# A change to a kernel

A Trainium2 kernel in raw Bass. Each change is traced through the code before it is run; then its result is given, and at the end why.

## The inputs

From the reference program:

~~~python
D_MODEL = 1024
BATCH = 1
SEQ = 512
DEPTH = 2
GRID_W = 64
CTX_LEN = 256
N_MIXERS = 4
MIX_CONV = 0
MIX_POOL = 1
MIX_MLA = 2
MIX_CHUNK = 3
BRANCH = D_MODEL
EPS = 1e-6
CONV_WIDTH = 31
POOL_WINDOWS = (2, 4, 8, 16)
POOL_GROUP = BRANCH // len(POOL_WINDOWS)
MLA_HEADS = D_MODEL // 128
MLA_NOPE = 128
MLA_ROPE = 64
MLA_V = 128
MLA_Q_RANK = 3 * D_MODEL // 8
MLA_KV_RANK = D_MODEL // 4
MLA_KVC = MLA_KV_RANK + MLA_ROPE
MLA_SCALE = (MLA_NOPE + MLA_ROPE) ** -0.5
ROPE_THETA = 10000.0
Q_BLOCK = 128
CHUNK = 128
CHUNK_GROUPS = 8
CHUNK_GC = BRANCH // CHUNK_GROUPS
N_MIXERS_2 = 2
FOURIER_GROUPS = 4
FOURIER_GROUP_DIM = D_MODEL // FOURIER_GROUPS
RET_HEADS = 4
RET_QK_DIM = D_MODEL // RET_HEADS
RET_V_DIM = 2 * RET_QK_DIM
RET_CHUNK = 128
ROPE_BASE = 10000.0
D_FF = -(-8 * D_MODEL // (3 * 256)) * 256
_drawn_inputs = setup_inputs
def setup_inputs(seed=0):
    out = dict(first_inputs(seed))
    for name, value in second_inputs(seed + 1).items():
        if name != "x":
            out[name + "_2"] = value
    return out
def setup_inputs(seed=0):
    import zlib
    import numpy as np
    out = dict(_drawn_inputs(seed))
    spreads = {}
    factors = {'norm_g': 3.66,
     'b_mod': 6.531,
     'cv_db': 8.0,
     'cv_ln_g': 8.0,
     'cv_ln_b': 24.666,
     'pl_scale': 6.11,
     'b_ada_2': 3.622,
     'norm_mix_g_2': 56.96,
     'norm_ffn_g_2': 7.585,
     'final_norm_g_2': 7.746,
     'b_ada_final_2': 4.284}
    for name, (base, spread) in spreads.items():
        noise = np.random.default_rng([zlib.crc32(name.encode()), seed]).standard_normal(out[name].shape)
        drawn = base * np.exp(spread * noise) if base else spread * noise
        out[name] = jnp.asarray(drawn.astype(out[name].dtype))
    for name, factor in factors.items():
        out[name] = (out[name] * factor).astype(out[name].dtype)
    return out
~~~

## The kernel

This version passes the check below. Parts that the changes do not touch are left out, as marked.

~~~python
from contextlib import ExitStack
import numpy as np
import concourse.bass as bass
from concourse import mybir
F32 = mybir.dt.float32
F32R = mybir.dt.float32r
ALU = mybir.AluOpType
ACT = mybir.ActivationFunctionType
P = 128
T = 512
D = 1024
DC = D // P
EPS = 1e-6
TAPS = 31
HALO = TAPS // 2
ROW = T + 2 * HALO
# ... lines 17 to 21 left out
DK = D // HEADS
DV = 2 * DK
# ... lines 24 to 27 left out
UNIT = 1024
# ... lines 29 to 32 left out
V_BIAS = V_C + 2 * DC
V_GAIN = V_BIAS + MOD_COLS
V_DW = V_GAIN + 7 * DC
V_DB = V_DW + TAPS * DC
V_LNG = V_DB + DC
V_LNB = V_LNG + DC
# ... lines 39 to 45 stand in the diff
G_START = 4
FIRST_PLACES = 10
BY_VECTOR = 2
def due(j, first):
    upto = lambda j: 0 if j < first else min(j + 1, 2 * (j - first + 1))
    return range(upto(j - 1), upto(j))
# ... lines 52 to 59 left out
def head_order(of):
    out = []
    for h in range(HEADS):
        out += [of("qk", h), of("v", h), of("sc", h)]
        if 0 < h < HEADS - 1:
            out.append(of("ro", h - 1))
        out += [of("g", h), of("av", h)]
    return out + [of("ro", HEADS - 2), of("ro", HEADS - 1)]
# ... lines 68 to 75 left out
R0, _ = starts(
    [("cv_ab", 16), ("cv_g", 8), ("cv_out", 8), ("pl_v", 8), ("pl_g", 8), ("pl_grp", 8), ("pl_out", 8),
     ("fr_1", 8), ("fr_2", 12), ("fr_out", 8)] + both_ffn(0, lambda n: 2 * n, 8)
    + head_order(lambda kind, h: (f"{kind}{h}", 8 if kind == "ro" else 4))
# ... lines 80 to 83 left out
Z0, _ = starts(
# ... lines 85 to 87 left out
ZH = Z0["q2"] - Z0["q1"]
# ... lines 89 to 95 left out
STATS = ["n0", "cv", "n1", "n2", "n3", "n4"] + [f"h{h}" for h in range(HEADS)] + ["n5", "n6"]
ST = {name: i for i, name in enumerate(STATS)}
# ... lines 98 to 103 left out
H0 = {n: DC * i for i, n in enumerate((0, 1, 3, 4, 5, 6))}
TW = T // 2 + 2
TAPS_FIRST = TAPS + 1 + 4 * TAPS
TAPS_LEFT = TAPS_FIRST + 2 * (TAPS - PE_TAPS)
def build_program(nc, t):
    with ExitStack() as ctx:
        sem = lambda name: ctx.enter_context(nc.semaphore(name))
        sb = lambda name, shape, dt=F32: ctx.enter_context(nc.sbuf_tensor(name, shape, dt))
        w_raw = sb("w_raw", [P, SLOTS, UNIT])
        w_hi = sb("w_hi", [P, SLOTS, UNIT], F32R)
        w_lo = sb("w_lo", [P, SLOTS, UNIT], F32R)
        x = sb("x", [P, DC, T])
        h_hi = sb("h_hi", [P, DC, T], F32R)
        h_lo = sb("h_lo", [P, DC, T], F32R)
        f_hi = sb("f_hi", [P, 8, T], F32R)
        sq = sb("sq", [P, T])
        ssum = sb("ssum", [P, T])
        diag = sb("diag", [P, T])
        rb = sb("rb", [P, T])
        ident = sb("ident", [P, P])
        ones = sb("ones", [P, P])
        vec = sb("vec", [P, V_COLS])
        c_1 = sb("c_1", [P, DC])
        c_2 = sb("c_2", [P, DC])
        mraw = sb("mraw", [P, MOD_COLS])
        mtmp = sb("mtmp", [P, SLOTS])
        mod = sb("mod", [P, MOD_COLS])
        aff = sb("aff", [P, DC])
        stdev = sb("stdev", [P, 4])
        rstd = sb("rstd", [P, 4])
        eps = sb("eps", [P, 1])
        spare = sb("spare", [P, 1])
        sign = sb("sign", [P, 2])
        sh = sb("sh", [P, DC, 2], F32R)
        sh_raw = sb("sh_raw", [P, 4 * GROUPS])
        sh_sum = sb("sh_sum", [P, 2 * GROUPS])
        def phase(*parts, above=8 * T):
            with ExitStack() as s:
                if above:
# ... lines 143 to 149 stand in the diff
            ("cv_acc", [P, DC, T], F32), ("cv_g", [P, DC, T], F32))
        _, m_buf, z_buf, s_buf, pl_v, pl_s, pl_cnt, pl_g = phase(
            ("under_pl", [P, SLOTS * UNIT], F32),
            ("m_buf", [P, 2, T], F32), ("z_buf", [P, 2, T], F32), ("s_buf", [P, 2, T], F32),
            ("pl_v", [P, 2, T + 2 * PAD], F32), ("pl_s", [P, 2, T + 2 * PAD], F32),
            ("pl_cnt", [P, len(WINDOWS), T], F32), ("pl_g", [P, DC, T], F32))
        first_place = lambda n: (
            mods_ring[:, n, :] if n < SLOTS else
            cv_acc[:].rearrange("p (s c) n -> p s (c n)", s=SLOTS)[:, n - SLOTS, :] if n < 2 * SLOTS else
            cv_y[:, (n - 2 * SLOTS + 2) * UNIT:(n - 2 * SLOTS + 3) * UNIT] if n < FIRST_PLACES else
# ... lines 160 to 162 left out
        _, _, fr_hi, fr_lo, ab_hi, ab_lo = phase(
# ... lines 164 to 166 left out
        yh, sg, _, rot, mask, qk_hi, qk_lo, v_hi, v_lo = phase(
# ... lines 168 to 170 left out
            ("v_hi", [P, 4, DV], F32R), ("v_lo", [P, 4, DV], F32R))
        table = lambda b: b[:].rearrange("p (s c) n -> p s (c n)", s=SLOTS)[:, :, 0:2 * TW]
        tab_hi, tab_lo = table(h_hi), table(h_lo)
        ps = lambda name: ctx.enter_context(nc.psum_tensor(name, [P, T], F32))
        bank = [ps(f"bank{b}") for b in range(SLOTS)]
        ps_stat, ps_bc = ps("ps_stat"), ps("ps_bc")
        fr_bank = bank + [ps_bc, ps_stat] + bank[2:]
        c_all = ctx.enter_context(nc.psum_tensor("c_all", [P, 2 * T], F32))
        raw_in = [sem(f"raw_in{s}") for s in range(SLOTS)]
        mods_in = [sem(f"mods_in{s}") for s in range(SLOTS)]
        first_in = [sem(f"first_in{n}") for n in range(FIRST_PLACES)]
        x_in = [sem(f"x_in{b}") for b in range(4)]
        vec_in, cnt_in, fr_in, rot_in, mask_in, y_out = (
            sem(n) for n in ("vec_in", "cnt_in", "fr_in", "rot_in", "mask_in", "y_out"))
        hi_done = sem("hi_done")
        lo_done = sem("lo_done")
        unit_used = sem("unit_used")
        tile_done = sem("tile_done")
        left = [sem(f"left_bank{b}") for b in range(SLOTS)]
        zeroed, const_ready, c_ready = sem("zeroed"), sem("const_ready"), sem("c_ready")
        msum_step, msum_copied = sem("msum_step"), sem("msum_copied")
        c_diag_ready, c_all_done = sem("c_diag_ready"), sem("c_all_done")
        first_sum, first_mod, x_sum = sem("first_sum"), sem("first_mod"), sem("x_sum")
        x_used, gain_ready = sem("x_used"), sem("gain_ready")
        rb_ready, xr_ready = sem("rb_ready"), sem("xr_ready")
        mod_step = sem("mod_step")
        sq_ready, sum_step, sq_used = sem("sq_ready"), sem("sum_step"), sem("sq_used")
        pair_sum = sem("pair_sum")
        pool_tap = sem("pool_tap")
        dg_in, pe_taps = sem("dg_in"), sem("pe_taps")
        product_ready = sem("product_ready")
        v_done = sem("v_done")
        stat_done, std_ready, rstd_ready, bc_done, mean_done, centered, scaled = (
            sem(n) for n in ("stat_done", "std_ready", "rstd_ready", "bc_done", "mean_done", "centered", "scaled"))
        m_ready, hh_ready, hl_ready = sem("m_ready"), sem("hh_ready"), sem("hl_ready")
        z_ready, zh_ready, zl_ready = sem("z_ready"), sem("zh_ready"), sem("zl_ready")
        halo_ready, y_ready, tap_done, ln_silu = sem("halo_ready"), sem("y_ready"), sem("tap_done"), sem("ln_silu")
# ... lines 208 to 213 stand in the diff
        def wait_unit(eng, name, n, i=0, per=SLOTS):
            eng.wait_ge(unit_used, per * i + (U0[name] + n + 1))
        def wait_left(eng, name, n, i=0, per=SLOTS):
            eng.wait_ge(left[n % SLOTS], (per // SLOTS) * i + ((R0[name] + n) // SLOTS + 1))
        def at(buf, i):
            return buf[:, i, :] if isinstance(i, int) else buf[:, bass.ds(i, 1), :].rearrange("p a n -> p (a n)")
        block = ctx.enter_context(nc.Block())
        @block.sync
        def _(sp):
            def four(name, a, first, width=UNIT, i=0, per_u=SLOTS, per_a=SLOTS, fresh=False):
                for s in range(SLOTS):
                    if not fresh:
                        sp.wait_ge(lo_done, per_u * i + (U0[name] + s + 1 - SLOTS))
                    src = a[bass.ds(per_a * i + (first + s), 1)].rearrange("a p n -> p (a n)")
                    sp.dma_start(w_raw[:, s, 0:width], src).then_inc(raw_in[s], 16)
# ... lines 229 to 231 left out
            def mods(g, i=0, per=1):
                for s in range(SLOTS):
                    if isinstance(g, int) and g == G_START:
                        sp.wait_ge(first_sum, FIRST_PLACES + s + 1)
                    else:
                        sp.wait_ge(msum_step, SLOTS * per * i + (SLOTS * (g - 1 - G_START) + s + 1))
                    src = t["w_mods"][bass.ds(SLOTS * per * i + (SLOTS * g + s), 1)].rearrange("a p n -> p (a n)")
                    sp.dma_start(mods_ring[:, s, :], src).then_inc(mods_in[s], 16)
            def first_blocks(a, b):
                for n in range(a, b):
                    if n >= FIRST_PLACES:
                        sp.wait_ge(first_sum, n - FIRST_PLACES + 1)
                    sp.dma_start(first_place(n), t["w_mods"][n]).then_inc(first_in[n % FIRST_PLACES], 16)
            sp.dma_start(vec[:], t["vectors"]).then_inc(vec_in, 16)
            for b in range(4):
                sp.dma_start(x[:, 2 * b:2 * b + 2, :], t["x_t"][:, 2 * b:2 * b + 2, :]).then_inc(x_in[b], 16)
            four("cv_ab", t["cv_ab"], 0, fresh=True)
            first_blocks(0, 2 * DC)
            four("cv_ab", t["cv_ab"], 0, i=1)
            mods(4)
# ... lines 252 to 257 stand in the diff
            four(later("cv_out", 0), t["cv_out"], 0)
            mods(6)
            four(later("cv_out", 1), t["cv_out"], SLOTS)
            mods(7)
            mods(8)
            mods(9)
            four(later("pl_v", 0), t["pl_v"], 0)
            sp.wait_ge(zl_ready, Z0["cv"] + DC)
            sp.dma_start(pl_cnt[:], t["pl_cnt"]).then_inc(cnt_in, 16)
            sp.dma_start(fr_raw, t["dft_feature"]).then_inc(fr_in, 16)
# ... lines 268 to 290 left out
            def ffn(layer, g):
                first_in = 0
                for p, n in enumerate(PARTS):
                    with sp.Fori(0, n // 2) as i:
# ... lines 295 to 301 left out
                    with sp.Fori(0, 2) as i:
# ... lines 303 to 310 left out
            def mask_load(h):
                sp.dma_start(mask[:], t["decay"][bass.ds(h, 1)].rearrange("a p n -> p (a n)")).then_inc(mask_in, 16)
            sp.wait_ge(zl_ready, Z0["f02"] + PARTS[2])
            sp.dma_start(rot[:], t["rotary"]).then_inc(rot_in, 16)
# ... lines 315 to 319 left out
            sp.wait_ge(zl_ready, Z0["p0"] + 4)
            mask_load(1)
            four("v1", t["ret"], 20)
            with sp.Fori(0, HEADS - 2) as h:
# ... lines 324 to 326 left out
                sp.wait_ge(zl_ready, ZH * h + (Z0["p1"] + 4))
# ... lines 328 to 330 left out
            for n in (HEADS - 2, HEADS - 1):
                four(f"ro{n}", t["ret"], 16 * n + 12)
            ffn(1, g)
            for c in range(DC):
                sp.wait_ge(out_ready, c + 1)
                sp.dma_start(t["y_t"][:, c, :], x[:, c, :]).then_inc(y_out, 16)
            sp.wait_ge(y_out, 16 * DC)
        @block.gpsimd
        def _(pool):
# ... lines 340 to 348 left out
            def lo_part(u, s):
                pool.wait_ge(hi_done, u + 1)
                pool.tensor_tensor(w_lo[:, s, :], w_raw[:, s, :], w_hi[:, s, :].bitcast(F32),
# ... lines 352 to 357 left out
            pool.wait_ge(hl_ready, DC)
            rows = cv_y[:].rearrange("p (c n) -> p c n", c=DC)
            pool.memset(rows[:, :, 0:HALO], 0.0)
            pool.memset(rows[:, :, HALO + T:ROW], 0.0).then_inc(halo_ready, 1)
# ... lines 362 to 413 left out
        def _(act):
            def refill(name, s, i=0, per=SLOTS):
                u = U0[name] + s + SLOTS
                if u >= N_UNITS:
                    return
                act.wait_ge(raw_in[u % SLOTS], 16 * (per // SLOTS) * i + 16 * (u // SLOTS + 1))
                act.wait_ge(unit_used, per * i + (u + 1 - SLOTS))
                act.activation(w_hi[:, u % SLOTS, :], w_raw[:, u % SLOTS, :], ACT.Copy).then_inc(hi_done, 1)
            def square(stat, c, src, i=0, per=0):
                if SS0[stat] + c:
                    act.wait_ge(sum_step, per * i + (SS0[stat] + c))
                if c == 0 and ST[stat]:
                    act.wait_ge(stat_done, i + ST[stat])
                act.activation(sq[:], src, ACT.Square).then_inc(sq_ready, 1)
            def load_table(function):
                act.activation(spare[:], eps[:], function)
            def std(stat, n):
                act.wait_ge(stat_done, stat + 1)
                act.wait_ge(const_ready, 1)
                act.activation(stdev[:], ps_stat[:, 0:4], ACT.Sqrt, bias=eps[:], scale=1.0 / n).then_inc(std_ready, 1)
            def norm(n):
                for c in range(DC):
                    act.wait_ge(m_ready, H0[n] + c + 1)
                    act.activation(h_hi[:, c, :], m_buf[:, c % 2, :], ACT.Identity,
                                   bias=mod[:, SHIFT[n] + c:SHIFT[n] + c + 1]).then_inc(hh_ready, 1)
            def hi(dst, q):
                act.activation(dst, z_buf[:, q, :], ACT.Copy).then_inc(zh_ready, 1)
# ... lines 441 to 479 left out
            def first_hi(u):
                act.wait_ge(raw_in[u], 16)
                act.activation(w_hi[:, u, :], w_raw[:, u, :], ACT.Copy).then_inc(hi_done, 1)
            def first_h(c):
                bias = mod[:, c:c + 1]
                if c < BY_VECTOR:
                    act.wait_ge(first_mod, 2 * c + 2)
                    act.wait_ge(m_ready, c + 1)
                    act.activation(h_hi[:, c, :], m_buf[:, c % 2, :], ACT.Identity, bias=bias).then_inc(hh_ready, 1)
# ... lines 489 to 492 left out
                act.wait_ge(hl_ready, max(c - 1, 1))
                act.activation(m[:], cv_g[:, c, :], ACT.Identity, bias=bias, scale=aff[:, c:c + 1]).then_inc(m_ready, 1)
                act.wait_ge(m_ready, c + 1)
                act.activation(h_hi[:, c, :], m[:], ACT.Copy).then_inc(hh_ready, 1)
# ... lines 497 to 507 left out
            def ab(i):
                for q in range(2):
# ... lines 510 to 512 left out
                    act.activation(cv_g[:, 2 * q, :], bank[2 * q][:], ACT.Copy).then_inc(left[2 * q], 1)
                    refill("cv_ab", 2 * q, i)
                    wait_unit(act, "cv_ab", 2 * q + 1, i)
                    act.activation(cv_g[:, 2 * q + 1, :], bank[2 * q + 1][:], ACT.Sigmoid).then_inc(left[2 * q + 1], 1)
# ... lines 517 to 528 left out
            def gate_tile(j):
                wait_unit(act, "cv_g", j)
                act.activation(cv_g[:, j, :], bank[j % SLOTS][:], ACT.Silu).then_inc(left[j % SLOTS], 1)
# ... lines 532 to 549 left out
            for c in range(DC + 1):
                if c in (2, 5):
                    gate_tile(SLOTS + 2 + c // 3)
                if c < DC:
                    act.wait_ge(scaled, c + 1)
# ... lines 555 to 562 left out
            for j in range(DC):
# ... lines 564 to 568 left out
                act.activation(pl_v[:, j % 2, PAD:PAD + T], bank[j % SLOTS][:], ACT.Copy).then_inc(left[j % SLOTS], 1)
# ... lines 570 to 572 left out
            for j in range(DC):
                wait_unit(act, "pl_g", j)
                act.activation(pl_g[:, j, :], bank[j % SLOTS][:], ACT.Silu).then_inc(left[j % SLOTS], 1)
# ... lines 576 to 590 left out
            act.wait_ge(rstd_ready, ST["n2"] + 1)
# ... lines 592 to 595 left out
            for k in range(GROUPS):
# ... lines 597 to 611 left out
                n = bank[(3 * k + 1) % SLOTS]
# ... lines 613 to 619 left out
                refill("fr_2", k)
            out("fr_out", "n3")
            std(ST["n3"], D)
            norm(3)
            def ffn(layer, stat):
                for p, n in enumerate(PARTS):
                    name = f"in{layer}{p}"
                    with act.Fori(0, n // 2) as i:
                        for q in range(2):
                            wait_unit(act, name, 2 * q, i)
                            act.wait_ge(left[2 * q + 1], i + R0[name] // SLOTS)
                            act.activation(s_buf[:, q, :], bank[2 * q][:], ACT.Silu).then_inc(left[2 * q], 1)
                            refill(name, 2 * q, i)
# ... lines 633 to 635 left out
                            refill(name, 2 * q + 1, i)
                    out(f"out{layer}{p}", stat if p == len(PARTS) - 1 else None)
            ffn(0, "n4")
            std(ST["n4"], D)
            norm(4)
            def v_and_scores(h, n, first_refill):
                for s in range(first_refill if n else 3, 3):
                    refill(f"v{n}", s, h, UH)
                for j in range(4):
                    if j < 3:
                        act.wait_ge(v_done, 3 * h + (3 * n + j + 1))
                    else:
                        for s in range(first_refill, 3 if n == 0 else first_refill):
                            refill(f"v{n}", s, h, UH)
                        wait_unit(act, f"v{n}", 3, h, UH)
                    act.activation(v_hi[:, j, :], bank[j][:], ACT.Copy).then_inc(vh_ready, 1)
                refill(f"v{n}", 3, h, UH)
# ... lines 653 to 655 left out
            def gate_silu(name, s, h=0):
                wait_unit(act, name, s, h, UH)
                act.activation(sg[:, s, :], bank[s][:], ACT.Silu).then_inc(left[s], 1)
                refill(name, s, h, UH)
            def copy_result(h, n):
                for j in range(4):
                    act.wait_ge(tile_done, 8 * h + (TD_HEAD + 8 * n + 4 + j + 1))
                    act.activation(yh[:, j, :], bank[j][:], ACT.Copy).then_inc(left[j], 1)
# ... lines 664 to 667 left out
            for s in range(SLOTS):
                refill("qk0", s)
# ... lines 670 to 673 left out
            def middle(h, n):
# ... lines 675 to 677 left out
                refill(f"qk{n + 1}", 0, h, UH)
                head_squares(h, n)
                refill(f"qk{n + 1}", 1, h, UH)
                for half in range(2):
# ... lines 682 to 684 left out
                    if half == 0:
                        refill(f"qk{n + 1}", 2, h, UH)
                        std(h + ST[f"h{n}"], DV)
                        refill(f"qk{n + 1}", 3, h, UH)
                refill(f"v{n + 1}", 0, h, UH)
                refill(f"v{n + 1}", 1, h, UH)
# ... lines 691 to 694 left out
            middle(0, 0)
            with act.Fori(0, HEADS - 2) as h:
                for s in range(SLOTS):
                    refill("ro0", s, h, UH)
                middle(h, 1)
            h = HEADS - 1
# ... lines 701 to 714 stand in the diff
            for j in range(DC):
                wait_left(act, name, j)
                square("n5", j, x[:, j, :])
                if j % 2:
                    refill(name, j // 2)
            std(ST["n5"], D)
            norm(5)
            ffn(1, "n6")
            std(ST["n6"], D)
            for c in range(DC):
                act.wait_ge(m_ready, H0[6] + c + 1)
# ... lines 726 to 728 left out
        def _(v):
# ... lines 730 to 759 left out
            def scaled_lo(dst_hi, dst_lo, stat, chunks):
                for c in chunks:
# ... lines 762 to 764 left out
            def inverse(stat):
                v.wait_ge(std_ready, stat + 1)
                v.reciprocal(rstd[:], stdev[:]).then_inc(rstd_ready, 1)
            def norm(n, stat, lo=True):
                if STATS[stat] not in AHEAD:
                    prepare(n)
                inverse(stat)
                v.wait_ge(aff_ready, n)
                v.wait_ge(bc_done, SPREAD[STATS[stat]] + 1)
                for c in range(DC + 1):
                    if c < DC:
                        if c >= 2:
                            v.wait_ge(hl_ready if lo else out_ready, (H0[n] if lo else 0) + c - 1)
                        v.scalar_tensor_tensor(m_buf[:, c % 2, :], x[:, c, :], aff[:, c:c + 1], ps_bc[:],
                                               ALU.mult, ALU.mult).then_inc(m_ready, 1)
                    if c and lo:
                        v.wait_ge(hh_ready, H0[n] + c)
                        v.scalar_tensor_tensor(h_lo[:, c - 1, :], m_buf[:, (c - 1) % 2, :],
                                               mod[:, SHIFT[n] + c - 1:SHIFT[n] + c],
                                               h_hi[:, c - 1, :].bitcast(F32), ALU.add,
                                               ALU.subtract).then_inc(hl_ready, 1)
# ... lines 786 to 804 left out
            def z_free(z, i=0, per=0):
                if not isinstance(i, int) or per * i + z >= 2:
                    v.wait_ge(zl_ready, per * i + (z - 1))
            def lo(dst, hi, z, q, i=0, per=0):
                v.wait_ge(zh_ready, per * i + (z + 1))
                v.tensor_tensor(dst, z_buf[:, q, :], hi, ALU.subtract).then_inc(zl_ready, 1)
            def out(name, n, stat, per_unit=1, g=None, upto=2, ahead=None, first=0, shift=None):
                for j in range(DC):
                    if g is not None and j < upto:
# ... lines 814 to 820 stand in the diff
                        add_square(stat, j)
                    if ahead is not None:
                        if j == first and shift:
                            shift_lo(int(stat[1]), shift)
                        scaled_lo(*ahead, stat, due(j, first))
            def first_sums(c):
# ... lines 827 to 836 left out
            def first_lo(c):
                v.wait_ge(hh_ready, c + 1)
                h = h_hi[:, c, :].bitcast(F32)
                if c < BY_VECTOR:
                    v.scalar_tensor_tensor(h_lo[:, c, :], m_buf[:, c % 2, :], mod[:, c:c + 1], h, ALU.add,
                                           ALU.subtract).then_inc(hl_ready, 1)
                else:
                    v.tensor_tensor(h_lo[:, c, :], (ps_stat, ps_bc)[c % 2][:], h, ALU.subtract).then_inc(hl_ready, 1)
# ... lines 845 to 855 left out
            inverse(ST["n0"])
# ... lines 857 to 869 left out
            def first_tap(q, c, k, bias=True):
                y, weight = cv_y[:, c * ROW + k:c * ROW + k + T], vec[:, V_DW + DC * k + c:V_DW + DC * k + c + 1]
# ... lines 872 to 876 left out
            def later_tap(q, c, k, out=None):
                if isinstance(k, int):
                    y, weight = cv_y[:, c * ROW + k:c * ROW + k + T], vec[:, V_DW + DC * k + c:V_DW + DC * k + c + 1]
                else:
                    y, weight = cv_y[:, bass.ds(k + c * ROW, T)], vec[:, bass.ds(DC * k + (V_DW + c), 1)]
# ... lines 882 to 896 left out
            for chunks in DVE_CHUNKS[1:]:
                first = PE_TAPS if chunks == DVE_CHUNKS[-1] else 0
                last = TAPS - 1
                v.wait_ge(y_ready, chunks[-1] + 1)
                for q, c in enumerate(chunks):
                    v.wait_ge(tap_done, done + (q - 1 if done > TAPS + 1 else 0))
                    first_tap(q, c, first)
                with v.Fori(first + 1, last) as k:
                    for q, c in enumerate(chunks):
                        v.wait_ge(tap_done, 2 * k + (done + q + 1 - 2 * (first + 1)))
                        later_tap(q, c, k)
                for q, c in enumerate(chunks):
# ... lines 909 to 912 left out
            v.wait_ge(pe_taps, 1)
            for q, c in enumerate(DVE_CHUNKS[-1]):
                v.wait_ge(tap_done, done + q - 1)
                v.tensor_tensor(cv_acc[:, c, :], bank[q][:], cv_acc[:, c, :], ALU.add).then_inc(tap_done, 1)
# ... lines 917 to 932 left out
            for c in range(DC + 2):
                if c < DC:
                    v.tensor_tensor(cv_acc[:, c, :], cv_acc[:, c, :], ps_bc[:], ALU.mult).then_inc(scaled, 1)
# ... lines 936 to 953 left out
            v.wait_ge(hh_ready, 2 * DC)
            v.wait_ge(hl_ready, 2 * DC)
# ... lines 956 to 1006 left out
            v.wait_ge(rstd_ready, ST["n2"] + 1)
# ... lines 1008 to 1020 left out
            for k in range(GROUPS):
                v.wait_ge(tile_done, 8 + 3 * k + 3)
                wait_left(v, "fr_2", 3 * k)
                for q in range(2):
                    z_free(Z0["fr"] + 2 * k + q)
                    done = (z_ready, left[(3 * k + 2) % SLOTS])[q]
                    both_halves(q, bank[(3 * k + 2) % SLOTS]).then_inc(done, 1)
# ... lines 1028 to 1085 left out
            def head_rest(h, n):
                for j in range(4):
                    v.wait_ge(vh_ready, 4 * h + (4 * n + j + 1))
                    v.tensor_tensor(v_lo[:, j, :], bank[j][:], v_hi[:, j, :].bitcast(F32),
                                    ALU.subtract).then_inc(left[j], 1)
                v.wait_ge(mask_in, 16 * h + 16 * (n + 1))
                for j in range(5):
                    if j < 4:
                        v.wait_ge(tile_done, 8 * h + (TD_HEAD + 8 * n + j + 1))
                        z_free(Z0[f"p{n}"] + j, h, ZH)
                        v.tensor_tensor(z_buf[:, j % 2, :], bank[j][:], mask[:, (3 - j) * P:(3 - j) * P + T],
                                        ALU.mult).then_inc(left[j], 1)
                    if j:
                        m = j - 1
                        lo(f_lo[:, 4 + m, :], f_hi[:, 4 + m, :].bitcast(F32), Z0[f"p{n}"] + m, m % 2, h, ZH)
            def head_add(h, n, tiles=range(DC)):
                for j in tiles:
                    wait_unit(v, f"ro{n}", j // 2, h, UH)
                    v.scalar_tensor_tensor(x[:, j, :], bank[j % SLOTS][:], gate(4, j), x[:, j, :],
                                           ALU.mult, ALU.add).then_inc(left[j % SLOTS], 1)
# ... lines 1106 to 1114 left out
            def head_center(h, n):
                v.wait_ge(mean_done, h + (n + 2))
                for j in range(4):
                    v.scalar_tensor_tensor(yh[:, j, :], ps_bc[:], -1.0 / DV, yh[:, j, :],
# ... lines 1119 to 1122 left out
            def head_gate(h, n):
                for j in range(4):
                    wait_left(v, f"g{n}", j, h, RH)
                    v.tensor_tensor(yh[:, j, :], yh[:, j, :], sg[:, j, :], ALU.mult).then_inc(scaled, 1)
            def head_result(h, n, y_hi, y_lo):
                z0 = Z0[f"y{n}"]
                v.wait_ge(bc_done, h + (SPREAD[f"h{n}"] + 1))
                for j in range(5):
                    if j < 4:
                        v.wait_ge(scaled, 4 * h + (DC + 4 * n + j + 1))
# ... lines 1133 to 1142 left out
            def middle(h, n):
# ... lines 1144 to 1147 left out
                inverse(h + ST[f"h{n}"])
# ... lines 1149 to 1153 left out
            with v.Fori(0, HEADS - 2) as h:
                head_add(h, 0)
                middle(h, 1)
            h = HEADS - 1
            head_sum(0, h)
            head_center(0, h)
# ... lines 1160 to 1170 stand in the diff
            norm(6, ST["n6"], lo=False)
        @block.tensor
        def _(pe):
            def three(out, w_h, w_l, m_h, m_l, start, stop):
                pe.matmul(out, w_h, m_h, start=start, stop=False)
                pe.matmul(out, w_h, m_l, start=False, stop=False)
# ... lines 1177 to 1182 left out
                pe.wait_ge(lo_done, per * i + (U0[name] + n + 1))
            def tile(s, k, a_hi, a_lo, chunks, offset=0):
                w = slice((offset + k) * P, (offset + k + 1) * P)
                return three(bank[s][:], w_hi[:, s, w], w_lo[:, s, w], a_hi[:, k, :], a_lo[:, k, :],
                             k == 0, k == chunks - 1)
            def four_tiles(name, first, a_hi, a_lo, chunks=DC, i=0, ready=None, together=SLOTS, upto=None):
# ... lines 1189 to 1213 stand in the diff
            def columns(src, start, stop):
                for j in range(4):
                    last = pe.matmul(ps_stat[:, j:j + 1], src[:, j * P:(j + 1) * P], ones[:, 0:1],
                                     start=start and j == 0, stop=stop and j == 3)
                return last
            def stat(name, i=0, per=0):
# ... lines 1220 to 1227 left out
                keep_busy(BUSY["std"], ps_bc)
# ... lines 1229 to 1237 left out
            def out(name, a_hi, a_lo, ready, together=SLOTS):
                four_tiles(name, 0, a_hi, a_lo, ready=ready, together=together)
                four_tiles(name, SLOTS, a_hi, a_lo)
# ... lines 1241 to 1251 left out
                columns((ssum, diag)[p % 2], p == 0, last).then_inc(stat_done if last else x_used, 1)
            pe.wait_ge(vec_in, 16)
            keep_busy(BUSY["std"], bank[0])
            spread(ST["n0"])
            keep_busy(BUSY["first norm"], bank[0])
            four_tiles("cv_ab", 0, h_hi, h_lo, ready=h_part(0), upto=DC - 2)
# ... lines 1258 to 1269 stand in the diff
            pe.wait_ge(tap_done, TAPS_FIRST)
            for c in (0, 2, 3, 4, 5, 1, 6, 7):
                if c == 1:
                    pe.wait_ge(pool_tap, TAPS)
                if c >= 6:
                    pe.wait_ge(tap_done, TAPS_LEFT + c - 5)
                last = pe.matmul(bank[2][:], ones[:], cv_acc[:, c, :], start=c == 0, stop=c == DC - 1)
# ... lines 1277 to 1280 left out
            between = {5: lambda: pair_columns(0), 8: lambda: pair_columns(1), 11: lambda: pair_columns(2),
                       14: lambda: pair_columns(3), 19: lambda: spread(ST["cv"])}
            for s in range(SLOTS):
# ... lines 1284 to 1287 left out
                for k in range(DC):
                    last = tile(s, k, h_hi, h_lo, DC)
                    if k == DC - 1:
                        last.then_inc(unit_used, 1)
                    if DC * s + k + 1 in between:
                        between[DC * s + k + 1]()
            out("cv_out", f_hi, f_lo, z_part("cv"), together=2)
            stat("n1")
            spread(ST["n1"])
            keep_busy(BUSY["norm"], ps_stat)
            for name in ("pl_v", "pl_g"):
                for b in range(2):
                    four_tiles(name, SLOTS * b, h_hi, h_lo, ready=h_part(1) if (name, b) == ("pl_v", 0) else None)
# ... lines 1301 to 1303 left out
            for k in range(GROUPS):
                unit_ready("pl_grp", k)
                for d in range(2):
                    bank_ready("pl_grp", 2 * k + d)
                    for c in range(2):
                        w = slice(c * GD + d * P, c * GD + (d + 1) * P)
                        pe.wait_ge(zl_ready, Z0["pv"] + 2 * k + c + 1)
                        last = three(bank[(2 * k + d) % SLOTS][:], w_hi[:, k, w], w_lo[:, k, w],
                                     f_hi[:, 2 * k + c, :], f_lo[:, 2 * k + c, :], c == 0, c == 1)
                last.then_inc(unit_used, 1)
            out("pl_out", h_hi, h_lo, z_part("pg"), together=2)
            pe.wait_ge(fr_const_lo, 1)
            pe.wait_ge(sh_lo, SH[2])
            for cols, at_ in ((slice(0, P), ps_bc[:, 0:2 * GROUPS]), (slice(P, P + 1), ps_bc[0:1, 2 * GROUPS:4 * GROUPS])):
                for c in range(2):
                    m = pe.matmul(at_, fr_hi[:, c, cols], sh[:, c::2, :], start=c == 0, stop=False)
                    if cols.start == c == 0:
                        m.then_inc(unit_used, SLOTS)
                    last = pe.matmul(at_, fr_lo[:, c, cols], sh[:, c::2, :], start=False, stop=c == 1)
            last.then_inc(sh_done, 1)
            for k in range(DC):
                pe.wait_ge(xa_lo, XA0["n2"] + k + 1)
                gg, c = k % 4 // 2, k % 2
                for tok in range(4):
# ... lines 1328 to 1332 left out
                    if k == 4 and tok == 1:
                        pe.wait_ge(std_ready, ST["n2"] + 1)
                    cols = slice(tok * P, (tok + 1) * P)
# ... lines 1336 to 1343 left out
            for k in range(GROUPS):
# ... lines 1345 to 1347 left out
                for part in range(3):
                    n = 3 * k + part
                    bank_ready("fr_2", n)
                    rows = bank[n % SLOTS][0:1, 0:TW] if part == 1 else bank[n % SLOTS][:, 0:TW]
                    c = k * GD + (0, P, P)[part]
                    cols = slice(c, c + 1) if part == 1 else slice(c, c + P)
                    for s in range(4):
                        slot, at_ = (2 if part == 2 else 0) + s // 2, slice((s % 2) * TW, (s % 2 + 1) * TW)
# ... lines 1356 to 1358 left out
            out("fr_out", f_hi, f_lo, z_part("fr"), together=2)
            stat("n3")
            spread(ST["n3"])
            keep_busy(BUSY["norm"], ps_stat)
            def ffn(layer, n):
                for p, chunks in enumerate(PARTS):
                    name = f"in{layer}{p}"
                    if p == 0:
                        four_tiles(name, 0, h_hi, h_lo, ready=h_part(n))
                    with pe.Fori(1 if p == 0 else 0, chunks // 2) as i:
                        four_tiles(name, 0, h_hi, h_lo, i=i)
                    four_tiles(f"out{layer}{p}", 0, f_hi, f_lo, chunks, ready=z_part(f"f{layer}{p}"),
                               together=2)
                    four_tiles(f"out{layer}{p}", SLOTS, f_hi, f_lo, chunks)
            ffn(0, 3)
            stat("n4")
            spread(ST["n4"])
            keep_busy(BUSY["norm"], ps_stat)
            SSH = SS0["h1"] - SS0["h0"]
            def qk_units(h, n, units):
                for s in units:
# ... lines 1380 to 1383 left out
                    last.then_inc(unit_used, 1)
            def v_units(h, n, units):
                for u in units:
                    unit_ready(f"v{n}", u, h, UH)
                    for tok in range(4):
                        if u == 0:
                            bank_ready(f"v{n}", tok, h, RH)
                        for kk in range(2):
                            k, cols = 2 * u + kk, slice(tok * P, (tok + 1) * P)
                            last = three(bank[tok][:], h_hi[:, k, cols], h_lo[:, k, cols],
                                         w_hi[:, u, kk * DV:(kk + 1) * DV], w_lo[:, u, kk * DV:(kk + 1) * DV],
# ... lines 1395 to 1397 left out
                    last.then_inc(unit_used, 1)
            def first_v():
                for toks, units in (((0, 1), (0, 1)), ((0, 1), (2, 3)), ((2,), range(SLOTS)), ((3,), range(SLOTS))):
                    for tok in toks:
                        if units[0] == 0:
                            bank_ready("v0", tok)
                        for u in units:
                            if tok == 0:
                                unit_ready("v0", u)
                            for k in (2 * u, 2 * u + 1):
                                cols, w = slice(tok * P, (tok + 1) * P), slice(k % 2 * DV, (k % 2 + 1) * DV)
                                last = three(bank[tok][:], h_hi[:, k, cols], h_lo[:, k, cols], w_hi[:, u, w],
                                             w_lo[:, u, w], k == 0, k == DC - 1)
                            if tok == 3:
                                last.then_inc(unit_used, 1)
                        if tok < 3 and units[-1] == SLOTS - 1:
                            last.then_inc(v_done, 1)
            def scores(h, n):
                z = Z0["qk0"] + 4 if n == 0 else Z0[f"k{n}"] + 2
                pe.wait_ge(zl_ready, ZH * h + z)
                for j in range(4):
                    bank_ready(f"sc{n}", j, h, RH)
                    cols = slice(j * P, (j + 1) * P)
                    for c in range(2):
                        last = three(bank[j][:], qk_hi[:, 2 + c, cols], qk_lo[:, 2 + c, cols],
                                     qk_hi[:, c, :], qk_lo[:, c, :], c == 0, c == 1)
                    last.then_inc(tile_done, 1)
            def project_unit(h, n, u, y_hi, y_lo, tiles=(0, 1)):
                unit_ready(f"ro{n}", u, h, UH)
                for d in tiles:
                    bank_ready(f"ro{n}", 2 * u + d, h, RH)
                    for k in range(4):
                        w = slice((4 * d + k) * P, (4 * d + k + 1) * P)
                        last = three(bank[(2 * u + d) % SLOTS][:], w_hi[:, u, w], w_lo[:, u, w], y_hi[:, k, :],
# ... lines 1432 to 1437 stand in the diff
                    return three(bank[(2 * u + d) % SLOTS][:], w_hi[:, u, w], w_lo[:, u, w], y_hi[:, k, :],
                                 y_lo[:, k, :], k == 0, k == 3)
                for k in range(4):
                    pe.wait_ge(zl_ready, ZH * h + (Z0[f"y{n}"] + k + 1))
                    for u in range(2):
                        if k == 0:
                            unit_ready(f"ro{n}", u, h, UH)
                        for d in range(2):
                            if k == 0:
                                bank_ready(f"ro{n}", 2 * u + d, h, RH)
                            last = share(u, d, k)
                        if k == 3:
                            last.then_inc(unit_used, 1)
                for u in range(2, SLOTS):
                    project_unit(h, n, u, y_hi, y_lo)
            def gate(h, n, units=range(SLOTS)):
                for s in units:
# ... lines 1455 to 1458 left out
                    last.then_inc(unit_used, 1)
            def result(h, n):
                pe.wait_ge(zl_ready, ZH * h + (Z0[f"p{n}"] + 4))
                for j in range(4):
                    bank_ready(f"av{n}", j, h, RH)
                    cols = slice(j * P, (j + 1) * P)
                    for s in range(4):
                        last = three(bank[j][:], v_hi[:, s, cols], v_lo[:, s, cols], f_hi[:, 4 + s, :],
                                     f_lo[:, 4 + s, :], s == 0, s == 3)
                    last.then_inc(tile_done, 1)
            four_tiles("qk0", 0, h_hi, h_lo, ready=h_part(4))
            first_v()
            scores(0, 0)
            def middle(h, n):
# ... lines 1473 to 1479 left out
                spread(h + ST[f"h{n}"])
# ... lines 1481 to 1489 left out
            third = lambda u, tiles=(0, 1): project_unit(0, h - 1, u, f_hi, f_lo, tiles)
# ... lines 1491 to 1496 left out
            spread(ST[f"h{h}"])
            third(3)
            for u in range(SLOTS):
                if u == 0:
                    unit_ready(f"ro{h}", 0)
                    for k in range(4):
                        pe.wait_ge(zl_ready, Z0[f"y{h}"] + k + 1)
                        for d in range(2):
                            if k == 0:
                                bank_ready(f"ro{h}", d)
# ... lines 1507 to 1515 stand in the diff
            ffn(1, 5)
            stat("n6")
            spread(ST["n6"])
TD_HEAD = 8 + 3 * GROUPS
def tiles_of(w):
    k, n = w.shape
    return w.reshape(k // P, P, n // P, P).transpose(2, 1, 0, 3).reshape(n // P, P, k)
def columns(v):
    return v.reshape(-1, P).T
def layout(a):
    out = {}
    out["x_t"] = a["x"][0].T.reshape(DC, P, T).transpose(1, 0, 2)
    gains = [a["norm_g"][0], a["norm_g"][1], a["norm_mix_g_2"][0], a["norm_ffn_g_2"][0],
             a["norm_mix_g_2"][1], a["norm_ffn_g_2"][1], a["final_norm_g_2"]]
    biases = [a["b_mod"].reshape(-1), a["b_ada_2"].reshape(-1), a["b_ada_final_2"]]
    out["vectors"] = np.concatenate(
        [columns(v) for v in [a["c"][0], a["c_2"][0], *biases, *gains, a["cv_dw"][0].reshape(-1), a["cv_db"][0],
                              a["cv_ln_g"][0], a["cv_ln_b"][0], a["pl_scale"][0]]], axis=1)
    mods = [w for w in (*a["w_mod"], *a["w_ada_2"], a["w_ada_final_2"])]
    w = np.concatenate(mods, axis=1).T.reshape(-1, P, D)
    first = w[:2 * DC].reshape(2, DC, P, D).transpose(1, 0, 2, 3).reshape(-1, P, D)
    out["w_mods"] = np.concatenate([first, w[2 * DC:]])
    cv = tiles_of(a["cv_w_in"][0])
    out["cv_ab"] = cv[:2 * DC].reshape(2, DC, P, D).transpose(1, 0, 2, 3).reshape(2 * DC, P, D)
    out["cv_g"] = cv[2 * DC:]
    taps = a["cv_dw"][0][:PE_TAPS].reshape(PE_TAPS, DC, P)
# ... lines 1542 to 1548 stand in the diff
    out["pl_grp"] = a["pl_w_grp"][0].reshape(GROUPS, 2, P, GD).transpose(0, 2, 1, 3).reshape(GROUPS, P, 2 * GD)
    out["pl_out"] = tiles_of(a["pl_w_out"][0])
    order = np.concatenate([np.r_[g * GD:g * GD + P, g * GD + P, g * GD + GD - 1:g * GD + P:-1]
                            for g in range(GROUPS)])
    out["fr_out"] = tiles_of(a["w_fourier_out_2"][0][order])
    for layer in range(2):
        gate_up = tiles_of(a["w_ffn_in_2"][layer])
        out[f"ff_in{layer}"] = gate_up.reshape(2, FC, P, D).transpose(1, 0, 2, 3).reshape(2 * FC, P, D)
# ... lines 1557 to 1561 left out
    for h in range(HEADS):
        q, k = (tiles_of(w_in[:, o + h * DK:o + (h + 1) * DK]) for o in (0, HEADS * DK))
        v = w_in[:, 2 * HEADS * DK + h * DV:2 * HEADS * DK + (h + 1) * DV]
        v = v.reshape(4, 2, P, DV).transpose(0, 2, 1, 3).reshape(4, P, 2 * DV)
        g0 = 2 * HEADS * DK + HEADS * DV + h * DV
        o = tiles_of(w_out[h * DV:(h + 1) * DV])
        ret += [q, k, v, tiles_of(w_in[:, g0:g0 + DV]),
                o.reshape(4, 2, P, DV).transpose(0, 2, 1, 3).reshape(4, P, 2 * DV)]
    out["ret"] = np.concatenate(ret)
    return out
def tables():
# ... lines 1573 to 1577 left out
    out["dft_feature"] = (feature * ortho).reshape(2, P, GD).transpose(1, 0, 2)
    s, tt = np.arange(T)[:, None], np.arange(TW)[None, :]
    both = np.concatenate([np.cos(angle(s, tt, T)), np.sin(angle(s, tt, T))])
    out["dft_token"] = both.reshape(4, 2, P, TW).transpose(0, 2, 1, 3).reshape(4, P, 2 * TW)
# ... lines 1582 to 1594 left out
def kernel(**inputs):
# ... lines 1596 to 1604 left out
    return np.ascontiguousarray(y.transpose(1, 0, 2).reshape(D, T).T[None])
~~~

## The check

Each version is built for the chip and then run in the instruction-level simulator with its race detector on. The run must end, and the outputs must be finite and agree with the reference within bounds. A version can fail by a data race, a semaphore race, a deadlock, NaN or inf, wrong values, a read of memory that it has not written, or a refusal by the build. The simulator fills memory that was never written with NaN and refuses most reads of bytes that still belong to an earlier tile.

## Change 1, to the kernel above

~~~diff
--- before.py
+++ after.py
@@ -39,7 +39,8 @@
 V_POOL = V_LNB + DC
 V_COLS = V_POOL + DC
 DVE_CHUNKS = ((0,), (2, 3), (4, 5), (6, 7))
-PE_TAPS = 16
+PE_TAPS = 18
+TAPS_APART = 16
 ACT_TAPS = 13
 BUSY = {"std": 1, "norm": 2, "conv": 6, "squares": 3, "layer norm": 4, "first norm": 4}
 SHIFT = [3 * DC * n for n in range(7)]
@@ -143,7 +144,8 @@
                     s.enter_context(nc.sbuf_tensor(f"above_{parts[0][0]}", [P, above], F32))
                 return [s.enter_context(nc.sbuf_tensor(n, shape, dt)) for n, shape, dt in parts]
         f_lo, = phase(("f_lo", [P, 8, T], F32R), above=0)
-        cv_dg, = phase(("cv_dg", [P, 2, PE_TAPS, P], F32), above=0)
+        cv_dg, = phase(("cv_dg", [P, 2, TAPS_APART, P], F32), above=0)
+        dg_rest = sb("dg_rest", [P, 2, (PE_TAPS - TAPS_APART) * P])
         mods_ring, = phase(("mods_ring", [P, SLOTS, UNIT], F32))
         _, cv_y, cv_acc, cv_g = phase(
             ("under_cv", [P, SLOTS * UNIT], F32), ("cv_y", [P, DC * ROW], F32),
@@ -208,6 +210,7 @@
         win_step, fr_const, fr_const_lo, ab_ready, vh_ready, rot_step = (
             sem(n) for n in ("win_step", "fr_const", "fr_const_lo", "ab_ready", "vh_ready", "rot_step"))
         out_ready = sem("out_ready")
+        first_half = sem("first_half")
         aff_ready, xa_hi, xa_lo, xa_used = sem("aff_ready"), sem("xa_hi"), sem("xa_lo"), sem("xa_used")
         sh_hi, sh_lo, sh_done, sh_copied, sh_ready = (
             sem(n) for n in ("sh_hi", "sh_lo", "sh_done", "sh_copied", "sh_ready"))
@@ -252,6 +255,7 @@
             with sp.Fori(2, 4) as i:
                 four("cv_ab", t["cv_ab"], 0, i=i)
             sp.dma_start(cv_dg[:], t["cv_dg"]).then_inc(dg_in, 16)
+            sp.dma_start(dg_rest[:], t["cv_dg_rest"]).then_inc(dg_in, 16)
             mods(5)
             for b in range(2):
                 four(later("cv_g", b), t["cv_g"], SLOTS * b)
@@ -701,14 +705,17 @@
             for s in range(SLOTS):
                 gate_silu(f"g{h}", s)
             copy_result(0, h)
+            load_table(ACT.Sqrt)
+            refill(f"ro{h - 1}", 0)
             head_squares(0, h)
-            refill(f"ro{h - 1}", 0)
+            std(ST[f"h{h}"], DV)
+            act.wait_ge(scaled, 4 * h + (DC + 3))
             refill(f"ro{h - 1}", 1)
-            std(ST[f"h{h}"], DV)
-            refill(f"ro{h - 1}", 2)
             for j in range(4):
                 act.wait_ge(z_ready, ZR0[f"y{h}"] + j + 1)
                 hi(v_hi[:, j, :], j % 2)
+                if j == 1:
+                    refill(f"ro{h - 1}", 2)
             refill(f"ro{h - 1}", 3)
             name = f"ro{HEADS - 1}"
             load_table(ACT.Sqrt)
@@ -814,7 +821,10 @@
                         sum_mods(g + j)
                     if ahead is not None and j == first and stat != "n2":
                         prepare(int(stat[1]))
-                    wait_unit(v, name, j // per_unit)
+                    if per_unit == 2 and j % 2 == 0:
+                        v.wait_ge(first_half, j // 2 + 1)
+                    else:
+                        wait_unit(v, name, j // per_unit)
                     v.scalar_tensor_tensor(x[:, j, :], bank[j % SLOTS][:], gate(n, j), x[:, j, :],
                                            ALU.mult, ALU.add).then_inc(left[j % SLOTS], 1)
                     if stat is not None and j < (DC if ahead else DC - 1):
@@ -1160,11 +1170,11 @@
             head_add(0, h - 1, (0, 1))
             head_sum_squares(0, h)
             head_add(0, h - 1, (2, 3))
+            inverse(ST[f"h{h}"])
             head_gate(0, h)
-            inverse(ST[f"h{h}"])
-            head_add(0, h - 1, (4, 5))
+            head_add(0, h - 1, (4,))
             head_result(0, h, v_hi, v_lo)
-            head_add(0, h - 1, (6, 7))
+            head_add(0, h - 1, (5, 6, 7))
             out(f"ro{h}", 4, "n5", per_unit=2)
             norm(5, ST["n5"])
             ffn(1, 5, "n6")
@@ -1189,25 +1199,31 @@
                 done = (upto or chunks // 2) if ready else 0
                 for s0 in range(0, SLOTS, together):
                     for k in range(done):
-                        ready(k)
+                        w = slice(k * P, (k + 1) * P)
+                        ready[0](k)
                         for s in range(s0, s0 + together):
                             if k == 0:
                                 unit_ready(name, first + s, i)
                                 bank_ready(name, first + s, i)
-                            tile(s, k, a_hi, a_lo, chunks)
+                            pe.matmul(bank[s][:], w_hi[:, s, w], a_hi[:, k, :], start=k == 0, stop=False)
+                            pe.matmul(bank[s][:], w_lo[:, s, w], a_hi[:, k, :], start=False, stop=False)
+                        ready[1](k)
+                        for s in range(s0, s0 + together):
+                            pe.matmul(bank[s][:], w_hi[:, s, w], a_lo[:, k, :], start=False, stop=k == chunks - 1)
                 for s in range(SLOTS):
                     if not ready:
                         unit_ready(name, first + s, i)
                         bank_ready(name, first + s, i)
                     for k in range(done, chunks):
                         if ready and s == 0:
-                            ready(k)
+                            ready[0](k)
+                            ready[1](k)
                         last = tile(s, k, a_hi, a_lo, chunks)
                     last.then_inc(unit_used, 1)
             def h_part(n):
-                return lambda k: pe.wait_ge(hl_ready, H0[n] + k + 1)
+                return (lambda k: pe.wait_ge(hh_ready, H0[n] + k + 1)), (lambda k: pe.wait_ge(hl_ready, H0[n] + k + 1))
             def z_part(name):
-                return lambda k: pe.wait_ge(zl_ready, Z0[name] + k + 1)
+                return (lambda k: pe.wait_ge(zh_ready, Z0[name] + k + 1)), (lambda k: pe.wait_ge(zl_ready, Z0[name] + k + 1))
             def keep_busy(n, out):
                 for _ in range(n):
                     pe.matmul(out[:], ones[:], vec[:, 0:T], start=True, stop=True)
@@ -1258,12 +1274,14 @@
             with pe.Fori(1, 4) as i:
                 four_tiles("cv_ab", 0, h_hi, h_lo, i=i)
             four_tiles("cv_g", 0, h_hi, h_lo)
-            pe.wait_ge(dg_in, 16)
+            pe.wait_ge(dg_in, 32)
             for q, c in enumerate(DVE_CHUNKS[-1]):
                 pe.wait_ge(y_ready, c + 1)
                 bank_ready("cv_g", SLOTS + q)
                 for k in range(PE_TAPS):
-                    last = pe.matmul(bank[q][:], cv_dg[:, q, k, :], cv_y[:, c * ROW + k:c * ROW + k + T],
+                    w = (cv_dg[:, q, k, :] if k < TAPS_APART else
+                         dg_rest[:, q, (k - TAPS_APART) * P:(k - TAPS_APART + 1) * P])
+                    last = pe.matmul(bank[q][:], w, cv_y[:, c * ROW + k:c * ROW + k + T],
                                      start=k == 0, stop=k == PE_TAPS - 1)
             last.then_inc(pe_taps, 1)
             bank_ready("cv_g", SLOTS + 2)
@@ -1432,6 +1450,7 @@
                                      y_lo[:, k, :], k == 0, k == 3)
                 if tiles[-1] == 1:
                     last.then_inc(unit_used, 1)
+                return last
             def project(h, n, y_hi, y_lo):
                 def share(u, d, k):
                     w = slice((4 * d + k) * P, (4 * d + k + 1) * P)
@@ -1507,9 +1526,11 @@
                             w = slice((4 * d + k) * P, (4 * d + k + 1) * P)
                             last = three(bank[d][:], w_hi[:, 0, w], w_lo[:, 0, w], v_hi[:, k, :], v_lo[:, k, :],
                                          k == 0, k == 3)
-                    last.then_inc(unit_used, 1)
+                            if k == 3:
+                                last.then_inc((first_half, unit_used)[d], 1)
                 else:
-                    project_unit(0, h, u, v_hi, v_lo)
+                    project_unit(0, h, u, v_hi, v_lo, (0,)).then_inc(first_half, 1)
+                    project_unit(0, h, u, v_hi, v_lo, (1,))
             stat("n5")
             spread(ST["n5"])
             keep_busy(BUSY["norm"], ps_stat)
@@ -1542,7 +1563,8 @@
     dg = np.zeros((P, 2, PE_TAPS, P), np.float32)
     for q, c in enumerate(DVE_CHUNKS[-1]):
         dg[np.arange(P), q, :, np.arange(P)] = taps[:, c].T
-    out["cv_dg"] = dg
+    out["cv_dg"] = dg[:, :, :TAPS_APART]
+    out["cv_dg_rest"] = dg[:, :, TAPS_APART:].reshape(P, 2, -1)
     out["cv_out"] = tiles_of(a["cv_w_out"][0])
     pl = tiles_of(a["pl_w_in"][0])
     out["pl_v"], out["pl_g"] = pl[:DC], pl[DC:]
~~~

### Trace

1. Hunks in order.
- Constants: `PE_TAPS` 16 to 18, new `TAPS_APART = 16`.
- Allocation: `cv_dg` becomes [P,2,16,P] F32; new `dg_rest` [P,2,256] F32, entered by `sb` between two `phase` calls.
- New semaphore `first_half`.
- sync: a second DMA on `dg_in`, into `dg_rest`.
- scalar tail: table load, refills of `ro2` and `std` reordered, a wait on `scaled`.
- vector `out`: even tiles wait on `first_half` when `per_unit == 2`.
- vector tail: `inverse` earlier, `head_add` of tile 5 later.
- tensor `four_tiles`: hi products, then lo products, with paired waits.
- tensor conv: `dg_in` 32, weights from `cv_dg` or `dg_rest`.
- `project_unit` returns its last matmul; the last projection signals `first_half` per even tile.
- layout: `cv_dg` is split, new `cv_dg_rest`.

2. Sizes. `cv_dg` is 2·16·128·4 = 16384 bytes per partition. `dg_rest` is 2·(18−16)·128·4 = 2048 bytes. `f_lo` is 8·512·4 = 16384 bytes.

3. Does the space still suffice? Fixed tensors: 49152 (w) + 65536 (x, h_hi, h_lo, f_hi) + 8192 (sq, ssum, diag, rb) + 1024 (ident, ones). `vec`, taking `V_C` as 0 and `MOD_COLS` as 160, has 512 columns, 2048 bytes. `c_1`, `c_2`: 64. `mraw`, `mod`: 1280. The remaining small ones come to 256. The sum is 127552. The conv phase adds 16384 (above) + 16384 (under_cv) + 8·542·4 = 17344 (cv_y) + 16384 + 16384 = 82880, giving 210432. With 2048 more it is 212480. The Trainium skill's page on SBUF gives about 208 KiB usable. That leaves a few hundred bytes, and padding of the small tensors to 32 bytes would take about 128. The Fourier and retention shapes are partly left out, so a refusal is not proven; the conv phase fits.

4. Where does `dg_rest` lie? `phase` opens `with ExitStack() as s`, enters its tensors and returns from inside the block, so they are released on return. `f_lo, = phase(..., above=0)` therefore takes bytes base to base+16384 and gives them back. `cv_dg, = phase(..., above=0)` takes the same bytes and gives them back. Next, `dg_rest = sb(...)` enters `ctx`, with the free region beginning again at base. The other phases confirm this scheme: they enter a placeholder `above_...` of 8·T floats, exactly the size of `f_lo`, to start beyond it. So `dg_rest` gets base to base+2048 and holds it to the end. Only phases entered later are shifted up by 2048; `f_lo` and `cv_dg` already have their addresses.

5. The overlap in elements: `cv_dg` at q=0, k=0..3 occupies 4·128·4 = 2048 bytes from base. `dg_rest[:, 0, :]` is the first 1024 bytes, over k=0 and 1; `dg_rest[:, 1, :]` is over k=2 and 3. The later `f_lo` chunk 0 occupies the same 2048 bytes, but it is written for `cv_out`, after the taps, so that pair matters less.

6. Who writes these bytes, and in what order?
`sp.dma_start(cv_dg[:], t["cv_dg"]).then_inc(dg_in, 16)`
`sp.dma_start(dg_rest[:], t["cv_dg_rest"]).then_inc(dg_in, 16)`
They stand next to each other with no wait between. The Trainium skill's DMA page states that two DMAs through one queue are not ordered in completion; only the first one's full completion count, waited on before issue, orders them. Here two writes to the same 2048 bytes in 128 partitions are in flight together. The wait `pe.wait_ge(dg_in, 32)` covers both before the read, but it does not order one against the other. This is a write-write race on every schedule.

7. Could the values survive anyway? At q=0, k=0 the tensor engine reads `cv_dg[:, 0, 0, :]`, meant as the diagonal of tap 0 of chunk 6. If `dg_rest` lands last, it holds tap 16's diagonal; if `cv_dg` lands last, k=16 reads tap 0's diagonal instead. For q=1, k=16 and 17 would read chunk 6's taps 2 and 3. Either order gives wrong taps, so the overlap is not harmless. The race exists at the writes, before any read.

8. Tap counts. `TAPS_FIRST` = 31+1+124 = 156; `TAPS_LEFT` = 156 + 2·13 = 182. The last vector pair runs k=18, the loop 19..29, and 30: 13 taps for each of two chunks, 26. The loop's wait at k=19 is 2·19 + done + q + 1 − 38 = done+q+1, the same form as before. It closes.

9. `four_tiles`: the hi products read `w_hi`, `w_lo` and `a_hi`. `unit_ready` waits `lo_done`, and `lo_part` waits `hi_done`, so both weight halves exist. `hh_ready` and `zh_ready` are incremented by the activations that write `a_hi`. The lo product then waits `hl_ready` or `zl_ready`. For k=0 the first matmul of each bank has `start=True`, and each bank holds one group. At k = chunks−1 the stop lies on the lo product when all chunks are done in this part; otherwise `tile` stops it. Closed.

10. `first_half`: unit 0 increments once at d=0, k=3, and units 1 to 3 once each from `project_unit(..., (0,))`. The waits are j//2+1 = 1, 2, 3, 4 at j=0, 2, 4, 6. Odd tiles wait `unit_used`, still incremented once per unit, because `tiles[-1] == 1` only on the second call. Any `out` call with `per_unit=2` in left-out lines cannot be checked; the printed one matches.

11. Is the new tail a cycle? Scalar waits `scaled` ≥ 4·3+8+3 = 23 after `std`. Vector now does `inverse`, needing that `std`, and then `head_gate`, reaching 24. No cycle. The early `refill("ro2", 0)` needs unit 0 of ro2 used; vector's `head_add(0, 2, (0, 1))` already precedes `head_sum_squares`, so that unit does not depend on the squares' sum.

12. Tile 5 of ro2 is evacuated after `head_result`. Tensor needs bank 1 at k=0 of ro3, after `third(3)`. `head_result` needs scalar's `hi` copies, which may wait through `refill("ro2", 2)` for unit 2; tensor issues it without needing ro3. No cycle appears in the printed lines; lines 1491 to 1496 are left out.

13. Weighing. Certain on every schedule is the pair of unordered DMAs of step 6 into the bytes shared by `dg_rest` and `cv_dg`, met when sync issues the second. Wrong conv taps would follow behind it. A space refusal would come earlier but the formable total is a few hundred bytes under. The forecast is a data race on the first 2048 bytes of `cv_dg`.

Verdict before the run: it fails with a data race (chance of passing: 5 in 100).

### Result

The version failed with a data race.

~~~text
RaceCondition: Single-core race (core 0)
WRITE(dg_rest) without proper synchronization with prior op WRITE(cv_dg) that updates dg_in to 16, but this WRITE only waited on dg_in >= 0. Both are SDMA packets (numbered per (queue, engine) ring, over the whole run, in the order their producers registered them): prior is packets on HWDGE queue of SP (qSPDynamicHW) engines 0,1,2,3,4,5,6,7,8,9,10,11,12,13,14,15 (#41 on engine 0); current is packets on HWDGE queue of SP (qSPDynamicHW) engines 0,1,2,3,4,5,6,7,8,9,10,11,12,13,14,15 (#42 on engine 0): same ring (engine 0), but no packet from #41 up to (not including) #42 carries DMB or WB, and a  [cut]
Prior Instruction I-144 :  SP DMACopy out=[dt.float32@cv_dg_set:[[4096, 128], [1, 4096]]] in=[dt.float32@cv_dg_in_set:[[4096, 128], [1, 4096]]] queue=qSPDynamicHW mode=Copy oob_is_err=True cce_op=AluOpType.bypass single_packet=False ant_dge_precooked=True  update:S[dg_in]+=16
Current Instruction I-145 :  SP DMACopy out=[dt.float32@dg_rest_set:[[512, 128], [1, 512]]] in=[dt.float32@cv_dg_rest_in_set:[[512, 128], [1, 512]]] queue=qSPDynamicHW mode=Copy oob_is_err=True cce_op=AluOpType.bypass single_packet=False ant_dge_precooked=True  update:S[dg_in]+=16
~~~

## Trying a fix

Steps 4 and 6 found it: I-144 writes `cv_dg`, I-145 `dg_rest`, and the second waited only for `dg_in >= 0`; the message is cut. A repair can give `dg_rest` bytes of its own; ordering the two DMAs alone would still destroy taps.

~~~diff
--- before.py
+++ after.py
@@ -144,7 +144,7 @@
                     s.enter_context(nc.sbuf_tensor(f"above_{parts[0][0]}", [P, above], F32))
                 return [s.enter_context(nc.sbuf_tensor(n, shape, dt)) for n, shape, dt in parts]
+        dg_rest = sb("dg_rest", [P, 2, (PE_TAPS - TAPS_APART) * P])
         f_lo, = phase(("f_lo", [P, 8, T], F32R), above=0)
         cv_dg, = phase(("cv_dg", [P, 2, TAPS_APART, P], F32), above=0)
-        dg_rest = sb("dg_rest", [P, 2, (PE_TAPS - TAPS_APART) * P])
         mods_ring, = phase(("mods_ring", [P, SLOTS, UNIT], F32))
         _, cv_y, cv_acc, cv_g = phase(
~~~

`dg_rest` keeps base to base+2048, and `f_lo` and `cv_dg` start at base+2048, ending where the later phases' placeholders end. Those phases keep the addresses with which the failing version was already built, so the space total does not grow. `dg_in` reaching 32 still covers both loads. The remaining risk is a later fault hidden by this one: the split of `four_tiles`, the `first_half` counts or the reordered tail, which rest partly on left-out lines. Chance of passing: 82 in 100.

The patched version passed the check.

The run confirms that the overlap was the only fault the check meets, and that the split of `four_tiles`, the `first_half` counts and the new tail pass it; the patched version was not run on a chip. The patch cures the fault by giving `dg_rest` its own bytes. It adds no wait, keeps the two loads in flight together, and gives up no part of the change. Any place among the fixed tensors before the first `phase` call, such as beside `stdev`, would serve.

## Why change 1 failed

The rule that decides the case has two halves. Tensors whose contexts have closed give their bytes to the next allocation, which the code shows in `phase`. Writes of two DMAs through one queue are not ordered, by the message and the Trainium skill's DMA page. Before the change a single load filled `cv_dg`, and the printed lines entered no lasting SBUF tensor after a `phase` call.

A chip would be harmed. If `dg_rest` lands last, taps 0 to 3 of chunk 6 use wrong diagonals; if `cv_dg` lands last, taps 16 and 17 of both chunks 6 and 7 do.

The trace in hindsight. The forecast was right. Steps 4 and 6 decided it, and they hold. The recount agrees: 127552 + 82880 + 2048 = 212480, a few hundred bytes under the about 208 KiB; 156 and 182 for the tap counts; 24 reached against a wait for 23. Building and running settled the space doubt of step 3, and the patched version, with the same 2048 bytes, settles the cycle doubts of steps 11 and 12 in the simulator. Step 3 took `V_C` and `MOD_COLS` by assumption; steps 10 and 12 leave unprinted lines open to a reader of the code alone.

To carry over. When a long-lived buffer is added among helpers that allocate and release at once, work out its start address from its place in the code, and look for any temporary buffer on the same bytes that is live at the same time.
